# A change to a kernel

A Trainium2 kernel in raw Bass. Each change is traced through the code before it is run; then its result is given, and at the end why.

## The inputs

From the reference program:

~~~python
D_MODEL = 1024
BATCH = 1
SEQ = 512
DEPTH = 2
POOL_GROUPS = 4
POOL_GROUP_DIM = 64
POOL_WINDOWS = (2, 4, 8, 16)
D_POOL = POOL_GROUPS * POOL_GROUP_DIM
D_CONV = 256
CONV_WIDTH = 31
N_HEADS = 8
N_KV_HEADS = 2
HEAD_DIM = 64
D_ATTN = N_HEADS * HEAD_DIM
D_KV = N_KV_HEADS * HEAD_DIM
IDX_HEADS = 8
IDX_DIM = 64
TOPK_MAX = 256
Q_BLOCK = 128
ROPE_THETA = 10000.0
N_BRANCH = 3
IN_SIZES = (D_POOL, 2 * D_CONV, D_ATTN, D_KV, D_KV, IDX_HEADS * IDX_DIM, IDX_DIM, IDX_HEADS, N_BRANCH * D_MODEL)
D_IN = sum(IN_SIZES)
D_FF = 2816
FFN_CONV_WIDTH = 3
LN_EPS = 1e-5
DEEPNORM_ALPHA = (2 * DEPTH) ** 0.25
DEEPNORM_BETA = (8 * DEPTH) ** -0.25
GRID_W = 64
CTX_LEN = 256
N_EVEN = (DEPTH + 1) // 2
N_ODD = DEPTH // 2
EPS = 1e-6
RWKV_HEAD = 64
RWKV_HEADS = (3 * D_MODEL // 4) // RWKV_HEAD
RWKV_W = RWKV_HEADS * RWKV_HEAD
LORA_W = 64
LORA_A = 64
FOUR_GROUPS = 4
FOUR_W = D_MODEL - RWKV_W
FOUR_GROUP_W = FOUR_W // FOUR_GROUPS
MIX_W = RWKV_W + FOUR_W
RWKV_GN_EPS = 64e-5
def setup_inputs(seed=0):
    out = dict(first_inputs(seed))
    for name, value in second_inputs(seed + 1).items():
        if name != "x":
            out[name + "_2"] = value
    return out
def setup_inputs(seed=0):
    import zlib
    import numpy as np
    out = dict(_drawn_inputs(seed))
    spreads = {}
    factors = {'b_in': 4.073,
     'conv_dw_b': 5.036,
     'conv_ln_g': 8.0,
     'conv_ln_b': 8.0,
     'ffn_dw_b': 4.527,
     'ev_w2_2': 5.599,
     'ev_lnx_b_2': 4.477}
    for name, (base, spread) in spreads.items():
        noise = np.random.default_rng([zlib.crc32(name.encode()), seed]).standard_normal(out[name].shape)
        drawn = base * np.exp(spread * noise) if base else spread * noise
        out[name] = __import__('jax').numpy.asarray(drawn.astype(out[name].dtype))
    for name, factor in factors.items():
        out[name] = (out[name] * factor).astype(out[name].dtype)
    return out
~~~

## The kernel

This version passes the check below. Parts that the changes do not touch are left out, as marked.

~~~python
import math
from contextlib import ExitStack, contextmanager
import numpy as np
import concourse.bass as bass
from concourse import mybir
F32 = mybir.dt.float32
F32R = mybir.dt.float32r
I32 = mybir.dt.int32
ALU = mybir.AluOpType
ACT = mybir.ActivationFunctionType
AX_X = mybir.AxisListType.X
P = 128
D = 1024
KD = D // P
L = 512
# ... lines 16 to 19 left out
TAPS = 31
HEADS, HEAD_DIM = 8, 64
TOPK = min(256, L // 4)
QB = L // P
# ... lines 24 to 30 left out
RW_HEADS = 12
# ... lines 32 to 34 left out
CH = 64
NCH = T2 // CH
RET_HEADS = 8
DECAY = math.exp(-0.5)
C_POOL, C_CONV, C_Q, C_K, C_V, C_QI, C_KI, C_WI, C_GATE = 0, 256, 768, 1280, 1408, 1536, 2048, 2112, 2120
PICKED = -3.0e38
FUTURE = -2.0e38
MASKED = -1.0e30
# ... lines 43 to 74 left out
    cut = np.zeros((P, 2, POOL_TAIL))
# ... lines 76 to 136 left out
    sems, held, turn = [], None, 0
# ... lines 138 to 141 left out
def stage(nc, names, ahead=None):
    ctx = ExitStack()
    Used.turn = 1 - Used.turn
    sems = []
    if ahead:
        sems += ahead.sems
        ctx.push(ahead.held)
    sems += [ctx.enter_context(nc.semaphore(f"{n}_{Used.turn}")) for n in names.split()]
    with nc.Block() as block:
        if Used.sems:
            @block.gpsimd
            def _(pool):
                clear(pool, Used.sems)
        yield block, sems
    if Used.held:
        Used.held.close()
    Used.sems, Used.held = sems, ctx
# ... lines 159 to 164 left out
    Used.sems, Used.held = [], None
class Chain:
    def __init__(self, engine, sem):
        self.engine, self.sem, self.count = engine, sem, 0
    def then(self, instruction):
        self.count += 1
        instruction.then_inc(self.sem, 1)
        self.engine.wait_ge(self.sem, self.count)
# ... lines 173 to 181 left out
        done = 0
# ... lines 183 to 217 left out
def layer_norm(nc, x, sq, stats, psum, mean_w, gain, bias, eps, silu=False, parts=None):
# ... lines 219 to 300 left out
class NormEnd:
    NAMES = "norm_scaled norm_shifted norm_rounded rest_dve rest_pool "
    COUNT = 5
    def __init__(self, nc, sems, x, stats, gain, bias, parts):
        self.nc, self.x, self.stats, self.gain, self.bias, self.parts = nc, x, stats, gain, bias, parts
        self.scaled, self.shifted, self.rounded, self.rest_dve, self.rest_pool = sems
    def act(self, act):
        S, x = self.nc.scalar, self.x
# ... lines 309 to 331 left out
    def __init__(self, nc, ctx, name, landing, width, split=2):
        sb = lambda what, n, dt: ctx.enter_context(nc.sbuf_tensor(f"{name}_{what}", [P, n, width], dt))
        self.landing, self.split = landing, split
        self.raw = sb("raw", landing, F32)[:, :, :]
        self.hi, self.lo = [], []
        if split:
            hi, lo = sb("hi", split, F32R), sb("lo", split, F32R)
            self.hi = [hi[:, i, :] for i in range(split)]
            self.lo = [lo[:, i, :] for i in range(split)]
class Ahead:
    turn = 0
    def __init__(self, nc, ring, loads, split=0):
        Ahead.turn = (Ahead.turn + 1) % 3
        self.nc, self.ring, self.loads, self.split = nc, ring, loads, split
        self.held = ExitStack()
        self.sems = [self.held.enter_context(nc.semaphore(f"ahead{Ahead.turn}_landed{i}")) for i in range(ring.landing)]
    def send(self, sp, i):
        for place, view in self.loads[i]:
            sp.dma_start(place(self.ring.raw[:, i, :]), view).then_inc(self.sems[i], 16)
    def width(self, i):
        return sum(math.prod(view.shape[1:]) for _, view in self.loads[i])
    def hi(self, act, i):
        act.wait_ge(self.sems[i], 16 * len(self.loads[i]))
        return self.nc.scalar.activation(self.ring.hi[i][:, 0:self.width(i)], self.ring.raw[:, i, 0:self.width(i)], ACT.Identity)
    def lo(self, i):
        n = self.width(i)
        return self.nc.vector.tensor_tensor(self.ring.lo[i][:, 0:n], self.ring.raw[:, i, 0:n],
                                            self.ring.hi[i][:, 0:n].bitcast(F32), ALU.subtract)
class Products:
    def __init__(self, nc, sems, ring, loads, groups, psum, regions, raw_tiles=(), both=(), ahead=None, pieces=1, need=None):
        self.nc, self.ring, self.loads, self.groups = nc, ring, loads, groups
        n = ring.landing
        self.landed = sems[:n]
        self.hi_done, self.first_lo_done, self.lo_done, self.ready, self.by_act, self.by_dve = sems[n:n + 6]
        self.more = sems[n + 6:]
        self.psum, self.regions, self.need = psum, regions, need
        count, self.lands = [0] * n, []
        for i, parts in enumerate(loads):
            count[i % n] += 16 * len(parts)
            self.lands.append(count[i % n])
        self.width = [sum(math.prod(view.shape[1:]) for _, view in parts) for parts in loads]
        self.last_of = {g[0]: i for i, g in enumerate(groups)}
        self.split_tiles = [t for t in range(len(loads)) if t not in raw_tiles]
        self.split_at = {t: i for i, t in enumerate(self.split_tiles)}
        self.whole = set(raw_tiles) | set(both)
        self.first = min(ring.split, len(self.split_tiles))
        self.sent, self.made = (n, ahead.split) if ahead else (0, 0)
# ... lines 379 to 382 left out
    def names(ring, ahead=None):
        landed = "" if ahead else " ".join(f"weights_landed{i}" for i in range(ring.landing))
        return landed + " hi_done first_lo_done lo_done products_ready evacuated_act evacuated_dve "
    def region(self, g):
        at, width = self.regions[self.region_at[g] % len(self.regions)]
        return self.psum[:, at:at + width]
    def evacuated(self, g, who):
        return sum(x[2] == who for x in self.groups[:g + 1])
# ... lines 391 to 395 left out
    def load(self, sp, start=0, stop=None):
# ... lines 397 to 402 left out
    def send_next(self, sp, ahead):
        n, tiles = self.ring.landing, len(self.loads)
        for i in range(n):
            self.place_free(sp, max(t for t in range(tiles) if t % n == i))
            ahead.send(sp, i)
    def split_hi(self, act, i):
        if i >= len(self.split_tiles) or i < self.made:
            return
        t, n = self.split_tiles[i], self.ring.split
        act.wait_ge(self.landed[t % self.ring.landing], self.lands[t])
        if i >= n:
            act.wait_ge(self.ready, self.last_of[self.split_tiles[i - n]] + 1)
        width, pieces = self.width[t], self.pieces if i == 0 else 1
        for j in range(pieces):
            a, b = width * j // pieces, width * (j + 1) // pieces
            self.nc.scalar.activation(self.ring.hi[i % n][:, a:b], self.ring.raw[:, t % self.ring.landing, a:b], ACT.Identity)\
                .then_inc(self.hi_done, 1)
    def split_before(self, act, g):
        tile = self.groups[g][0]
        if g == 0:
            for i in range(self.ring.split):
                self.split_hi(act, i)
        elif self.groups[g - 1][0] != tile and tile in self.split_at and self.split_at[tile]:
            self.split_hi(act, self.split_at[tile] + self.ring.split - 1)
    def count(self, i):
        return i + 1 - self.made + (self.pieces - 1)
    def wait_lo(self, engine, i):
        if i < self.made:
            return
        if i < self.first:
            engine.wait_ge(self.first_lo_done, self.count(i))
        else:
            engine.wait_ge(self.lo_done, i - self.first + 1)
    def make_lo(self, engine, ops, i, done):
        t, pieces = self.split_tiles[i], self.pieces if i == 0 else 1
        n, width = self.ring.split, self.width[t]
        for j in range(pieces):
            a, b = width * j // pieces, width * (j + 1) // pieces
            engine.wait_ge(self.hi_done, self.count(i) - pieces + j + 1)
            ops.tensor_tensor(self.ring.lo[i % n][:, a:b], self.ring.raw[:, t % self.ring.landing, a:b],
                              self.ring.hi[i % n][:, a:b].bitcast(F32), ALU.subtract).then_inc(done, 1)
    def split_first(self, dve):
        for i in range(self.made, self.first):
            self.make_lo(dve, self.nc.vector, i, self.first_lo_done)
# ... lines 447 to 449 left out
    def multiply(self, pe, g):
        tile, products, who = self.groups[g]
        by_piece = g == 0 and self.pieces > 1
        if g == 0 or self.groups[g - 1][0] != tile:
            if tile in self.whole:
                pe.wait_ge(self.landed[tile % self.ring.landing], self.lands[tile])
            if tile in self.split_at and not by_piece:
                self.wait_lo(pe, self.split_at[tile])
        prior = self.region_at[g] - len(self.regions)
        if prior >= 0 and (g == 0 or self.groups[g - 1][2]):
            before = self.groups[self.finals[prior]][2]
            pe.wait_ge(self.by_act if before == "act" else self.by_dve, self.evacuated(self.finals[prior], before))
        raw = self.ring.raw[:, tile % self.ring.landing, :]
        hi = lo = None
# ... lines 464 to 476 stand in the diff
        return view if width is None else view[:, :, left:left + width]
    return place
def ffn(nc, ring, loads, groups, n_up, thirds, psum, u, cv, hidden, h, col, ahead, norm_of):
    with stage(nc, Products.names(ring, ahead) + NormEnd.NAMES + "step convolved activated multiplied rounded parted", ahead) as (block, sems):
        def need(pe, g, i):
            if i % 3 == 0:
                if g == 0:
                    norm.wait(pe, i // 3)
                elif n_up <= g < n_up + len(thirds):
                    pe.wait_ge(parted, thirds[g - n_up][0] + i // 3 + 1)
        s = Products(nc, sems, ring, loads, groups, psum, [(512 * b, 512) for b in range(8)], ahead=ahead, need=need)
        norm = norm_of(s.more[:NormEnd.COUNT])
        step, convolved, activated, multiplied, rounded, parted = s.more[NormEnd.COUNT:]
# ... lines 490 to 560 left out
def between(nc, pool_in, pool_w, pw, pool_y, conv, o, sq, stats, psum, mean_w, col, parts, ahead):
# ... lines 562 to 565 left out
    V, S = nc.vector, nc.scalar
# ... lines 567 to 639 left out
def merge_and_out(nc, ring, loads, groups, n_merge, psum, gates, early, y3, merged, wo_parts, h, ahead, next_tiles):
    with stage(nc, Products.names(ring, ahead) + "step opened merged rounded rested", ahead) as (block, sems):
# ... lines 642 to 645 left out
        step, opened, merged_, rounded, rested = s.more
# ... lines 647 to 678 left out
        def _(dve):
# ... lines 680 to 684 left out
            for m in range(KD):
                dve.wait_ge(opened, opened_by[m])
                for j in range(3):
                    g = 3 * m + j
                    dve.wait_ge(s.ready, g + 1)
                    nc.vector.tensor_tensor(y3[:, j, :], s.region(g), gates[:, j * KD + m, :], ALU.mult).then_inc(s.by_dve, 1)
                dve.wait_ge(s.by_dve, 3 * m + 3)
                chain.then(nc.vector.tensor_tensor(y3[:, 0, :], y3[:, 0, :], y3[:, 1, :], ALU.add))
                nc.vector.tensor_tensor(merged[:, m, :], y3[:, 0, :], y3[:, 2, :], ALU.add).then_inc(merged_, 1)
                dve.wait_ge(merged_, m + 1)
                if m:
                    rest(m - 1)
            rest(KD - 1)
            for m in range(KD):
# ... lines 699 to 730 stand in the diff
            @block.gpsimd
            def _(pool):
# ... lines 733 to 888 stand in the diff
        s = Products(nc, sems, ring, loads, groups, psum, regions, raw_tiles, both)
        @block.sync
        def _(sp):
            s.load(sp)
        @block.gpsimd
# ... lines 894 to 902 left out
        def _(act):
            for g, group in enumerate(groups):
                s.split_before(act, g)
                if group[2] == "act":
                    act.wait_ge(s.ready, g + 1)
                    evacuate(g, s.region(g)).then_inc(s.by_act, 1)
# ... lines 909 to 919 left out
def dense(nc, offset, n_k, moving, step=256, columns=None, start=True, stop=True):
    def product(k, i, which, part):
        def issue(raw, hi, lo, region):
            at = offset + k * step
            to = region[:, columns[0]:columns[1]] if columns else region
            return nc.tensor.matmul(to, (hi, lo)[which][:, at:at + P], moving(k)[part],
                                    start=start and k == 0 and i == 0, stop=stop and k == n_k - 1 and i == 2)
        return issue
    return [product(k, i, which, part) for k in range(n_k) for i, (which, part) in enumerate(((0, 0), (0, 1), (1, 0)))]
def moving_of(parts):
    return lambda k: (parts[0][:, k, :], parts[1][:, k, :])
# ... lines 931 to 942 left out
def transpose_in(nc, x_tokens, h, psum, ident, x_dram):
    with stage(nc, "x_landed turned taken") as (block, sems):
        x_landed, turned, taken = sems
# ... lines 946 to 968 left out
        positions_landed, step, reduced, cos_arg, made, stored = sems
# ... lines 970 to 997 left out
def first_block_layer(nc, l, w, h, parts, common, psum, rope_dram, columns):
    ident, mean_d, rot64 = common["ident"], common["mean_d"], common["rot64"]
    w_in = layer(w["w_in"], l).rearrange("(k p) n -> p k n", p=P)
# ... lines 1001 to 1028 left out
    col = lambda name, i=0: cols(columns, at[name] + i)
    whole = ExitStack()
    ring = Ring(nc, whole, "weights", 2, KD * P)
    with ExitStack() as ctx:
        sb = lambda name, shape: ctx.enter_context(nc.sbuf_tensor(name, shape, F32))
        gates = sb("gates", [P, 3 * KD, L])
        queries = sb("queries", [P, 8, L])
        q, qi = queries[:, 0:4, :], queries[:, 4:8, :]
        keys = sb("keys", [P, 3, L])
        kd, ki = keys[:, 0:2, :], keys[:, 2, :]
        v = sb("v", [P, QB, P])
        wi = sb("w_idx", [P, QB, 8])
        pool_in = sb("pool_in", [P, 2, L])
        conv = sb("conv", [P, 2, L])
        with ExitStack() as inner:
# ... lines 1044 to 1065 left out
            def by_token(start, n, bias_at, kind):
                loads.append([(block_of(0, KD, n), w_in[:, :, start:start + n])])
                made = []
                for b in range(QB):
                    for k in range(KD + 1):
                        def issue(raw, hi, lo, region, k=k, b=b):
                            out = region[:, b * n:(b + 1) * n]
                            if k == KD:
                                return nc.tensor.matmul(out, ones[:, :], vrow[:, bias_at:bias_at + n], start=False, stop=True)
                            return nc.tensor.matmul(out, h[:, k, b * P:(b + 1) * P], raw[:, k * n:(k + 1) * n],
                                                    start=k == 0, stop=False)
# ... lines 1077 to 1082 left out
            twice(C_K, "k0")
            twice(C_K + 64, "k1")
            twice(C_KI, "ki")
            by_token(C_WI, 8, P, "wi")
            wi_tile = len(loads) - 1
            for i in range(4):
# ... lines 1089 to 1096 stand in the diff
                    "ki": lambda i: ki, "qi": lambda i: qi[:, i, :]}
            bias_of = {"q": "b_q", "k0": "b_k0", "k1": "b_k1", "ki": "b_ki", "qi": "b_qi"}
            roped = [(g, home[kind](i)) for g, (kind, i) in enumerate(what) if kind in home]
            rope_at = {g: n for n, (g, _) in enumerate(roped)}
            done_at = {w_: g for g, w_ in enumerate(what)}
            def evacuate(g, region):
# ... lines 1103 to 1118 left out
            with stage(nc, names) as (block, sems):
                s = Products(nc, sems, ring, loads, groups, psum, [(512 * b, 512) for b in range(6)], (v_tile, wi_tile), pieces=4)
                rows_zeroed, rows_landed, bias_landed, rope_landed, ones_ready, columns_turned, columns_ready, turned, roped_out, step = s.more
                def transfer(engine, start):
                    engine.wait_ge(rows_zeroed, 1)
                    for view, tile, r, to in pieces[start::2]:
                        k, width = view.shape
                        engine.dma_start(rows[r:r + k, tile, to:to + width], view).then_inc(rows_landed, 16)
                @block.sync
                def _(sp):
                    s.load(sp, 0, 2)
                    transfer(sp, 0)
                    sp.dma_start(rope[:, :, :], rope_dram).then_inc(rope_landed, 16)
# ... lines 1132 to 1137 stand in the diff
                @block.tensor
                def _(pe):
                    for g in range(len(groups)):
                        s.multiply(pe, g)
                        if g == 0:
                            pe.wait_ge(rows_landed, 16 * len(pieces))
                            for i in range(3):
                                last = nc.tensor.transpose(rotated[1][:, i * P:(i + 1) * P], rows[:, i, :], ident)
# ... lines 1146 to 1148 left out
                        if g - 1 in rope_at:
                            n = rope_at[g - 1]
                            pe.wait_ge(s.by_act, s.evacuated(g - 1, "act"))
                            if n >= 2:
                                pe.wait_ge(roped_out, n - 1)
                            nc.tensor.matmul(rotated[n % 2], rot64, roped[n][1], start=True, stop=True).then_inc(turned, 1)
# ... lines 1155 to 1164 left out
                def _(dve):
# ... lines 1166 to 1173 left out
                    def turn(n):
                        x = roped[n][1]
                        dve.wait_ge(turned, n + 1)
                        chain.then(nc.vector.tensor_tensor(rope_t[:, n % 2, :], rotated[n % 2], sin, ALU.mult))
                        chain.then(nc.vector.tensor_tensor(x, x, cos, ALU.mult))
                        nc.vector.tensor_tensor(x, x, rope_t[:, n % 2, :], ALU.add).then_inc(roped_out, 1)
# ... lines 1180 to 1191 left out
                    taps, done, between_ropes = 2 * (TAPS + 1), 18, 3
# ... lines 1193 to 1195 left out
                    for n in range(len(roped)):
# ... lines 1197 to 1199 left out
                        done = min(done + between_ropes, taps)
                    for j in range(done, taps):
                        tap(j)
                    for i in range(2):
                        dve.wait_ge(s.by_act, s.evacuated(done_at[("pool", i)], "act"))
                        a, b = sums[:, 0, :], sums[:, 1, :]
                        for half in range(2):
                            ps = slice(64 * half, 64 * half + 64)
# ... lines 1208 to 1214 left out
                            cut = common["pool_cut"][ps, i * POOL_TAIL:(i + 1) * POOL_TAIL]
                            x = pool_in[ps, i, :]
                            other = sums[ps, which, 0:POOL_TAIL]
                            chain.then(nc.vector.tensor_tensor(other, src[:, 0:POOL_TAIL], cut, ALU.mult))
                            chain.then(nc.vector.scalar_tensor_tensor(x[:, POOL_TAIL:], src[:, POOL_TAIL:], 1.0 / win,
                                                                      x[:, POOL_TAIL:], ALU.mult, ALU.subtract))
# ... lines 1221 to 1230 stand in the diff
        ffn_loads = [[(block_of(0, KD, P), wu[:, :, D_FF * part + P * i:D_FF * part + P * i + P])] for i in range(KF) for part in range(2)]
        ffn_loads += [[(block_of(0, b - a, P), wd[:, a:b, P * m:P * m + P])] for m in range(KD) for a, b in thirds]
        with ExitStack() as inner:
            sbi = lambda name, shape: inner.enter_context(nc.sbuf_tensor(name, shape, F32))
            pool_y = sbi("pool_y", [P, 2, L])
            pool_w = sbi("pool_w", [P, 2, 64])
# ... lines 1237 to 1249 left out
            ahead = Ahead(nc, ring, loads, split=1)
# ... lines 1251 to 1254 left out
    with whole, ExitStack() as inner:
        hidden = [inner.enter_context(nc.sbuf_tensor(n, [P, KF, L], F32R)) for n in ("hidden_hi", "hidden_lo")]
        stats = inner.enter_context(nc.sbuf_tensor("stats1", [P, L], F32))[:, :]
        with nc.sbuf_tensor("sq1", [P, KD, L], F32) as sq:
# ... lines 1259 to 1262 left out
        groups = [(i, dense(nc, 0, KD, moving_of(parts), step=P), "act") for i in range(n_up)]
# ... lines 1264 to 1266 left out
        gain, bias = (columns[:, at[n]:at[n] + KD] for n in ("ln1_g", "ln1_b"))
# ... lines 1268 to 1281 left out
    ring = Ring(nc, ctx, "ada", 4, KD * 512, split=0)
    tiles, per_tile = 6 * DEPTH, 512 // P
    made_rows = ctx.enter_context(nc.sbuf_tensor("mod_rows", [P, 2, 512], F32))
    loads, groups = [], []
# ... lines 1286 to 1293 left out
        groups.append((i, [row_product(k) for k in range(KD)], "act"))
# ... lines 1295 to 1297 left out
    def turn(pe, i, s):
        turned, taken = s.more
        pe.wait_ge(s.by_act, i + 1)
        if i >= 2:
            pe.wait_ge(taken, i - 1)
        for c in range(per_tile):
            x = turned_at(i, c)
            last = nc.tensor.matmul(psum[:, x:x + 2], made_rows[:, i % 2, c * P:(c + 1) * P], fold, start=True, stop=True)
        last.then_inc(turned, 1)
# ... lines 1307 to 1315 left out
        turned, taken = s.more
# ... lines 1317 to 1329 left out
        spans, done = [], 1024 - sum(x[0].shape[2] for x in pieces)
# ... lines 1331 to 1333 left out
        lo, hi = spans[0][0], 1024
# ... lines 1335 to 1390 left out
def even_layer(nc, w, h, xc, common, psum, columns, at, mod, coef):
    ident = common["ident"]
    col = lambda name, i=0: cols(columns, at[name] + i)
    spill = lambda name, chunks, tokens=T2: nc.dram_tensor(name + "_spill", [P, chunks, tokens], F32, kind="Internal").ap()
    gates_dram, u_dram, o_dram, xc_dram = spill("gates", 8), spill("mixed", 20), spill("recurrence", RW_PAIRS), spill("context", KD, CTX)
    with ExitStack() as ctx:
        sb = lambda name, shape: ctx.enter_context(nc.sbuf_tensor("second_" + name, shape, F32))
        u = sb("mixed_in", [P, 20, T2])
        with ExitStack() as inner:
            sbi = lambda name, shape: inner.enter_context(nc.sbuf_tensor("second_" + name, shape, F32))
            gated = sbi("gated", [P, 10, T2])
            with ExitStack() as inner2:
                parts = [inner2.enter_context(nc.sbuf_tensor(n, [P, KD, T2], F32R)) for n in ("hn_hi", "hn_lo")]
                with nc.sbuf_tensor("stats_e", [P, T2], F32) as stats:
# ... lines 1405 to 1407 left out
                raw = inner2.enter_context(nc.sbuf_tensor("raw", [P, 2, T2], F32))
                mus = inner2.enter_context(nc.sbuf_tensor("mus", [P, 7, 20], F32))
# ... lines 1410 to 1479 left out
        sb = lambda name, shape: ctx.enter_context(nc.sbuf_tensor("second_" + name, shape, F32))
# ... lines 1481 to 1523 left out
        ps = slice(64 * hf, 64 * hf + 64)
        last = nc.tensor.matmul(out[ps, :], lhsT[ps, :], rhs[ps, :], start=start, stop=stop)
# ... lines 1526 to 1529 left out
class Recurrence:
    NAMES = "nv_ready nv_taken wau_ready wau_taken mr_ready mr_taken s_ready state_ready out_ready o_added "
    COUNT = 10
# ... lines 1533 to 1535 left out
    def __init__(self, nc, sems, i, buf, psum, eye, alone=False):
# ... lines 1537 to 1553 left out
        first = slot_of(self.i, self.starts[g])
# ... lines 1555 to 1623 left out
        b, S = self.buf, self.nc.scalar
# ... lines 1625 to 1667 left out
def rwkv(nc, w, u_dram, o_dram, xc, common, psum, col, at, columns):
    passes = 2 * RW_PAIRS
    with ExitStack() as ctx:
        sb = lambda name, *shape: ctx.enter_context(nc.sbuf_tensor("second_" + name, [P, *shape], F32))
# ... lines 1672 to 1681 left out
        V, S, PE, G = nc.vector, nc.scalar, nc.tensor, nc.gpsimd
# ... lines 1683 to 2045 left out
        sb = lambda name, shape: ctx.enter_context(nc.sbuf_tensor("second_" + name, shape, F32))
# ... lines 2047 to 2117 left out
def over_tokens(nc, offset, parts, split, step=256):
    made = []
# ... lines 2120 to 2124 left out
    loads = [[(block_of(0, KD, width), wo[:, :, width * i:width * (i + 1)])] for i in range(D // width)]
    with ExitStack() as ctx:
        parts = [ctx.enter_context(nc.sbuf_tensor(f"y{n}_{part}", [P, KD, n], F32R)) for part in ("hi", "lo")]
        split_chunks(nc, [y[:, i, :] for i in range(KD)], parts)
        groups = [(m // per, over_tokens(nc, (m % per) * P, parts, split, step=width), "act") for m in range(KD)]
        ring = Ring(nc, ctx, f"out{n}", 2, KD * width)
# ... lines 2131 to 2134 left out
        sb = lambda name, shape: ctx.enter_context(nc.sbuf_tensor("second_" + name, shape, F32))
# ... lines 2136 to 2301 left out
                    def weigh(hd):
                        dve.wait_ge(decay_ready, hd + 1)
                        if hd >= 2:
                            dve.wait_ge(o_ready, hd - 1)
                        for c in range(6):
                            n = hd * 6 + c
                            dve.wait_ge(scores_ready, n + 1)
                            if c < 2:
                                factor = far[:, hd % 2, P * (1 - c):P * (1 - c) + L]
                            else:
                                factor = near[:, hd % 2, P * (5 - c):P * (5 - c) + L]
                            nc.vector.tensor_tensor(weighed[:, hd % 2, c, :], scores(n), factor, ALU.mult).then_inc(weighted_ready, 1)
# ... lines 2314 to 2342 left out
        sb = lambda name, shape: ctx.enter_context(nc.sbuf_tensor("second_" + name, shape, F32))
# ... lines 2344 to 2374 left out
        V, S = nc.vector, nc.scalar
# ... lines 2376 to 2426 left out
        sb = lambda name, shape, dt=F32: ctx.enter_context(nc.sbuf_tensor(name, shape, dt))
        psum = ctx.enter_context(nc.psum_tensor("psum", [P, 8 * 512], F32))
# ... lines 2429 to 2432 left out
        common = {n: table[:, CONST_AT[n][0]:sum(CONST_AT[n])] for n in COMMON}
# ... lines 2434 to 2470 left out
~~~

## The check

Each version is built for the chip and then run in the instruction-level simulator with its race detector on. The run must end, and the outputs must be finite and agree with the reference within bounds. A version can fail by a data race, a semaphore race, a deadlock, NaN or inf, wrong values, a read of memory that it has not written, or a refusal by the build. The simulator fills memory that was never written with NaN and refuses most reads of bytes that still belong to an earlier tile. The race detector takes semaphore waits and drains, with what follows from them, as order. Queue order serves between TensorE's matmuls and transposes, except in the row-tile case below; on another engine it does not order a compute instruction's write after an earlier compute instruction's read, whatever the distance. It also counts as data races, when nothing orders them, two engines on one PSUM bank and 32-partition quadrant, reads included; two matmuls from different row tiles of one tiling mode into one bank and quadrant; and two Pool instructions in which different Q7 cores both read or both write the same 16 partitions, the cores being counted from each operand's start partition. A wait on an engine's compute instruction covers its earlier compute instructions. Most reads of SBUF or PSUM bytes last written under another tensor's name are refused, padding included.

## Change 1, to the kernel above

~~~diff
--- before.py
+++ after.py
@@ -464,13 +464,29 @@
         if tile in self.split_at:
             i = self.split_at[tile] % self.ring.split
             hi, lo = self.ring.hi[i], self.ring.lo[i]
-        for i, issue in enumerate(products):
+        last = self.issue(pe, g, products, 0, raw, hi, lo, by_piece)
+        last.then_inc(self.ready, 1)
+    def multiply_part(self, pe, g, part, parts):
+        tile, products, who = self.groups[g]
+        if part == 0:
+            self.wait_lo(pe, self.split_at[tile])
+            prior = g - len(self.regions)
+            if prior >= 0:
+                pe.wait_ge(self.by_act, self.evacuated(prior, "act"))
+        i = self.split_at[tile] % self.ring.split
+        n = len(products)
+        a, b = n * part // parts, n * (part + 1) // parts
+        last = self.issue(pe, g, products[a:b], a, None, self.ring.hi[i], self.ring.lo[i], False)
+        if part == parts - 1:
+            last.then_inc(self.ready, 1)
+    def issue(self, pe, g, products, first, raw, hi, lo, by_piece):
+        for i, issue in enumerate(products, first):
             if by_piece and i * self.pieces % len(products) < self.pieces:
                 pe.wait_ge(self.first_lo_done, i * self.pieces // len(products) + 1)
             if self.need:
                 self.need(pe, g, i)
             last = issue(raw, hi, lo, self.region(g))
-        last.then_inc(self.ready, 1)
+        return last
 def block_of(at, k, n, left=0, width=None):
     def place(slot):
         view = slot[:, at:at + k * n].rearrange("p (k n) -> p k n", k=k)
@@ -699,32 +715,37 @@
                 g = n_merge + m
                 dve.wait_ge(s.ready, g + 1)
                 nc.vector.scalar_tensor_tensor(h[:, m, :], h[:, m, :], ALPHA, s.region(g), ALU.mult, ALU.add).then_inc(s.by_dve, 1)
-GATES_WHILE_PICKING = (0, 3, 4, 4)
-GATES_AFTER_HEAD = ((), (5,), (5,), (5,))
-def attention(nc, q, kd, qi, ki, v, wi, o, psum, common, ring, loads, groups, evacuate):
+LATE_GATES = 14
+GATE_PARTS = 8
+PARTS_WHILE_PICKING = (0, 20, 28, 32)
+def attention(nc, q, kd, qi, ki, v, wi, o, psum, common, ring, loads, groups, evacuate, ahead):
     ident = common["ident"]
     with ExitStack() as ctx:
         sb = lambda name, shape: ctx.enter_context(nc.sbuf_tensor(name, shape, F32))
         relu = sb("relu", [P, 2, L])
         score = sb("score", [P, L])
-        left_out = score
+        left_out = sb("left_out", [P, L])
+        top8 = sb("top8", [P, 8])
         prob = sb("prob", [P, HEADS, L])
         prob_t = sb("prob_t", [P, 2, QB, 4, P])
-        top8 = sb("top8", [P, 8])
         stat = sb("stat", [P, 3, HEADS])
         names = ("logits_ready logits_taken weighted step scores_ready scores_taken max_ready "
                  "exp_ready normed turned turned_taken pv_ready o_taken")
-        places, g = {}, 0
-        for b in range(QB):
-            for place, count in [("pick", GATES_WHILE_PICKING[b])] + [(h, 1) for h in GATES_AFTER_HEAD[b]]:
-                places[b, place] = range(g, g + count)
-                g += count
-        assert g == len(groups)
-        with stage(nc, Products.names(ring) + names) as (block, sems):
-            s = Products(nc, sems, ring, loads, groups, psum, [(2 * 512, 512), (3 * 512, 512)])
+        places = [(b, h) for b in range(QB) for h in [-1] * (b > 0) + list(range(HEADS + 3))]
+        parts_at, done = {}, 0
+        for b, h in places:
+            count = PARTS_WHILE_PICKING[b] if h < 0 else 1 if h < HEADS else 0
+            parts_at[b, h] = range(done, done + count)
+            done += count
+        assert done == GATE_PARTS * len(groups)
+        with stage(nc, Products.names(ring, ahead) + names, ahead) as (block, sems):
+            s = Products(nc, sems, ring, loads, groups, psum, [(4 * 512, 512), (5 * 512, 512)], ahead=ahead)
             (logits_ready, logits_taken, weighted, step, scores_ready, scores_taken, max_ready,
              exp_ready, normed, turned, turned_taken, pv_ready, o_taken) = s.more
             bank = lambda b, n=512: psum[:, b * 512:b * 512 + n]
+            score_bank = lambda n, width: bank(n % 2, width)
+            logit_bank = lambda n, width: bank(2 + n % 2, width)
+            half_of = lambda h: slice(64 * (h % 2), 64 * (h % 2) + 64)
             @block.sync
             def _(sp):
                 s.load(sp)
@@ -733,156 +754,155 @@
                 s.split_lo(pool)
             @block.tensor
             def _(pe):
-                def logits(b, h, idx):
-                    ps = slice(64 * (h % 2), 64 * (h % 2) + 64)
-                    if h < 2:
-                        pe.wait_ge(scores_taken, (b - 1) * HEADS + HEADS - 1 + h)
-                    else:
-                        pe.wait_ge(logits_taken, idx - 1)
-                    nc.tensor.matmul(bank(idx % 2, (b + 1) * P), qi[ps, h // 2, b * P:(b + 1) * P],
+                def scores(b, h):
+                    n, ps = b * HEADS + h, half_of(h)
+                    if n >= 2:
+                        pe.wait_ge(scores_taken, n - 1)
+                    nc.tensor.matmul(score_bank(n, (b + 1) * P), q[ps, h // 2, b * P:(b + 1) * P],
+                                     kd[ps, h // 4, 0:(b + 1) * P], start=True, stop=True).then_inc(scores_ready, 1)
+                def logits(b, i):
+                    n, h = (b - 1) * HEADS + i, i ^ 1
+                    ps = half_of(h)
+                    if n >= 2:
+                        pe.wait_ge(logits_taken, n - 1)
+                    nc.tensor.matmul(logit_bank(n, (b + 1) * P), qi[ps, h // 2, b * P:(b + 1) * P],
                                      ki[ps, 0:(b + 1) * P], start=True, stop=True).then_inc(logits_ready, 1)
-                def scores(b, h):
-                    n = b * HEADS + h
-                    ps = slice(64 * (h % 2), 64 * (h % 2) + 64)
-                    if h >= 2:
-                        pe.wait_ge(scores_taken, n - 1)
-                    elif b:
-                        pe.wait_ge(logits_taken, (b - 1) * HEADS + HEADS - 1 + h)
-                    nc.tensor.matmul(bank(n % 2, (b + 1) * P), q[ps, h // 2, b * P:(b + 1) * P],
-                                     kd[ps, h // 4, 0:(b + 1) * P], start=True, stop=True).then_inc(scores_ready, 1)
                 def turn(b, h):
                     n = b * HEADS + h
                     pe.wait_ge(normed, n + 1)
-                    if n >= 2:
-                        pe.wait_ge(turned_taken, n - 1)
-                    for s in range(b + 1):
-                        last = nc.tensor.transpose(psum[:, (4 + n % 2) * 512 + s * P:(4 + n % 2) * 512 + (s + 1) * P],
-                                                   prob[:, h, s * P:(s + 1) * P], ident)
+                    if n >= 1:
+                        pe.wait_ge(turned_taken, n)
+                    for s_ in range(b + 1):
+                        last = nc.tensor.transpose(bank(6)[:, s_ * P:(s_ + 1) * P], prob[:, h, s_ * P:(s_ + 1) * P], ident)
                     last.then_inc(turned, 1)
                 def values(b, n):
                     done = 2 * b + n
                     pe.wait_ge(turned_taken, b * HEADS + 4 * n + 4)
-                    if done >= 2:
-                        pe.wait_ge(o_taken, done - 1)
-                    for e in range(2):
-                        for s in range(b + 1):
-                            last = nc.tensor.matmul(psum[64 * e:64 * e + 64, (6 + done % 2) * 512:(6 + done % 2) * 512 + 2 * P],
-                                                    v[:, s, 64 * n:64 * n + 64], prob_t[:, n, s, e::2, :],
-                                                    start=s == 0, stop=s == b)
+                    if done >= 1:
+                        pe.wait_ge(o_taken, done)
+                    for s_ in range(b + 1):
+                        for e in range(2):
+                            last = nc.tensor.matmul(bank(7, 2 * P)[64 * e:64 * e + 64, :], v[:, s_, 64 * n:64 * n + 64],
+                                                    prob_t[:, n, s_, e::2, :], start=s_ == 0, stop=s_ == b)
                     last.then_inc(pv_ready, 1)
-                idx = 0
-                for b in range(QB):
-                    if b:
-                        for h in range(HEADS):
-                            logits(b, h, idx)
-                            idx += 1
-                    for g in places[b, "pick"]:
-                        s.multiply(pe, g)
-                    for h in range(HEADS + 3):
-                        if h < HEADS:
-                            scores(b, h)
-                        if h >= 3:
-                            turn(b, h - 3)
-                            if (h - 3) % 4 == 3:
-                                values(b, (h - 3) // 4)
-                        for g in places.get((b, h), ()):
-                            s.multiply(pe, g)
+                def ahead_of(b, h):
+                    scores(b, h)
+                    if b + 1 < QB:
+                        logits(b + 1, h)
+                ahead_of(0, 0)
+                for b, h in places:
+                    if h < 0:
+                        ahead_of(b, 0)
+                    elif h + 1 < HEADS:
+                        ahead_of(b, h + 1)
+                    for part in parts_at[b, h]:
+                        s.multiply_part(pe, part // GATE_PARTS, part % GATE_PARTS, GATE_PARTS)
+                    if h >= 3:
+                        turn(b, h - 3)
+                    if h in (7, HEADS + 2):
+                        values(b, h // HEADS)
             @block.scalar
             def _(act):
-                idx = 0
                 taken = 0
-                def take_groups(until):
+                def take_gates(stop):
                     nonlocal taken
-                    while taken < until:
-                        if taken:
-                            s.split_before(act, taken)
+                    while GATE_PARTS * (taken + 1) <= stop:
                         act.wait_ge(s.ready, taken + 1)
                         evacuate(taken, s.region(taken)).then_inc(s.by_act, 1)
+                        s.split_hi(act, taken + ring.split)
                         taken += 1
-                for i in range(ring.split):
-                    s.split_hi(act, i)
-                for b in range(QB):
-                    if b:
-                        for h in range(HEADS):
-                            act.wait_ge(logits_ready, idx + 1)
-                            if idx >= 2:
-                                act.wait_ge(weighted, idx - 1)
-                            nc.scalar.activation(relu[:, idx % 2, 0:(b + 1) * P], bank(idx % 2, (b + 1) * P), ACT.Relu,
-                                                 scale=(HEAD_DIM * HEADS) ** -0.5).then_inc(logits_taken, 1)
-                            idx += 1
-                    if b:
-                        take_groups(places[b, "pick"].stop)
-                    def exp(h):
-                        act.wait_ge(max_ready, b * HEADS + h + 1)
-                        x = prob[:, h, 0:(b + 1) * P]
-                        nc.scalar.activation(x, x, ACT.Exp, bias=stat[:, 0, h:h + 1], accum_out=stat[:, 1, h:h + 1])\
-                            .then_inc(exp_ready, 1)
-                    def take(h):
-                        n = b * HEADS + h
-                        act.wait_ge(turned, n + 1)
-                        if b and h % 4 == 0:
-                            act.wait_ge(pv_ready, 2 * (b - 1) + h // 4 + 1)
-                        nc.scalar.activation(prob_t[:, h // 4, 0:b + 1, h % 4, :],
-                                             bank(4 + n % 2, (b + 1) * P).rearrange("p (s n) -> p s n", n=P), ACT.Identity)\
-                            .then_inc(turned_taken, 1)
-                    for h in range(HEADS + 3):
-                        if h < HEADS:
-                            exp(h)
-                        if h >= 3:
-                            take(h - 3)
-                        if places.get((b, h - 1)):
-                            take_groups(places[b, h - 1].stop)
+                def rectify(b, i):
+                    n = (b - 1) * HEADS + i
+                    act.wait_ge(logits_ready, n + 1)
+                    if n >= 2:
+                        act.wait_ge(weighted, n - 1)
+                    nc.scalar.activation(relu[:, n % 2, 0:(b + 1) * P], logit_bank(n, (b + 1) * P), ACT.Relu,
+                                         scale=(HEAD_DIM * HEADS) ** -0.5).then_inc(logits_taken, 1)
+                def exp(b, h):
+                    act.wait_ge(max_ready, b * HEADS + h + 1)
+                    x = prob[:, h, 0:(b + 1) * P]
+                    nc.scalar.activation(x, x, ACT.Exp, bias=stat[:, 0, h:h + 1], accum_out=stat[:, 1, h:h + 1])\
+                        .then_inc(exp_ready, 1)
+                def take(b, h):
+                    n = b * HEADS + h
+                    act.wait_ge(turned, n + 1)
+                    if b and h % 4 == 0:
+                        act.wait_ge(pv_ready, 2 * (b - 1) + h // 4 + 1)
+                    nc.scalar.activation(prob_t[:, h // 4, 0:b + 1, h % 4, :],
+                                         bank(6, (b + 1) * P).rearrange("p (s n) -> p s n", n=P), ACT.Identity)\
+                        .then_inc(turned_taken, 1)
+                for b, h in places:
+                    if 0 <= h < HEADS:
+                        if b + 1 < QB:
+                            rectify(b + 1, h)
+                        exp(b, h)
+                    if h >= 3:
+                        take(b, h - 3)
+                    if (b, h) == (0, 0):
+                        for i in range(ring.split):
+                            s.split_hi(act, i)
+                    take_gates(parts_at[b, h].stop if h < 0 else parts_at[b, h].start)
+                take_gates(GATE_PARTS * len(groups))
             @block.vector
             def _(dve):
-                s.split_first(dve)
                 chain = Chain(dve, step)
-                idx = 0
-                for b in range(QB):
+                def weigh(b, i):
+                    n, S, h = (b - 1) * HEADS + i, (b + 1) * P, i ^ 1
+                    dve.wait_ge(logits_taken, n + 1)
+                    if i == 0:
+                        made = nc.vector.tensor_scalar(score[:, 0:S], relu[:, n % 2, 0:S], wi[:, b, h:h + 1], None, ALU.mult)
+                    else:
+                        dve.wait_ge(weighted, n)
+                        made = nc.vector.scalar_tensor_tensor(score[:, 0:S], relu[:, n % 2, 0:S], wi[:, b, h:h + 1],
+                                                              score[:, 0:S], ALU.mult, ALU.add)
+                    made.then_inc(weighted, 1)
+                def pick(b):
                     S = (b + 1) * P
+                    dve.wait_ge(weighted, b * HEADS)
+                    diag = score[:, b * P:S]
+                    chain.then(nc.vector.tensor_tensor(diag, diag, common["future"], ALU.add))
+                    for _ in range(TOPK // 8):
+                        chain.then(nc.vector.max(top8[:, :], score[:, 0:S]))
+                        chain.then(nc.vector.match_replace(score[:, 0:S], top8[:, :], score[:, 0:S], PICKED))
+                    chain.then(nc.vector.tensor_scalar(left_out[:, 0:S], score[:, 0:S], -2.5e38, MASKED, ALU.is_gt, ALU.mult))
+                def peak(b, h):
+                    n, S = b * HEADS + h, (b + 1) * P
+                    dve.wait_ge(scores_ready, n + 1)
                     if b:
-                        for h in range(HEADS):
-                            dve.wait_ge(logits_taken, idx + 1)
-                            if h == 0:
-                                made = nc.vector.tensor_scalar(score[:, 0:S], relu[:, idx % 2, 0:S], wi[:, b, 0:1], None, ALU.mult)
-                            else:
-                                made = nc.vector.scalar_tensor_tensor(score[:, 0:S], relu[:, idx % 2, 0:S], wi[:, b, h:h + 1],
-                                                                      score[:, 0:S], ALU.mult, ALU.add)
-                            made.then_inc(weighted, 1)
-                            idx += 1
-                            dve.wait_ge(weighted, idx)
-                        diag = score[:, b * P:S]
-                        chain.then(nc.vector.tensor_tensor(diag, diag, common["future"], ALU.add))
-                        for _ in range(TOPK // 8):
-                            chain.then(nc.vector.max(top8[:, :], score[:, 0:S]))
-                            chain.then(nc.vector.match_replace(score[:, 0:S], top8[:, :], score[:, 0:S], PICKED))
-                        chain.then(nc.vector.tensor_scalar(left_out[:, 0:S], score[:, 0:S], -2.5e38, MASKED, ALU.is_gt, ALU.mult))
-                    else:
-                        chain.then(nc.vector.tensor_copy(left_out[:, 0:P], common["masked"]))
-                    def peak(h):
-                        n = b * HEADS + h
-                        dve.wait_ge(scores_ready, n + 1)
-                        if b:
-                            dve.wait_ge(turned, n - HEADS + 1)
-                        nc.vector.scalar_tensor_tensor(prob[:, h, 0:S], bank(n % 2, S), HEAD_DIM ** -0.5, left_out[:, 0:S],
-                                                       ALU.mult, ALU.add).then_inc(scores_taken, 1)
-                        dve.wait_ge(scores_taken, n + 1)
-                        nc.vector.tensor_reduce(stat[:, 0, h:h + 1], prob[:, h, 0:S], AX_X, ALU.max, negate=True)\
-                            .then_inc(max_ready, 1)
-                    def norm(h):
-                        dve.wait_ge(exp_ready, b * HEADS + h + 1)
-                        chain.then(nc.vector.reciprocal(stat[:, 2, h:h + 1], stat[:, 1, h:h + 1]))
-                        nc.vector.tensor_scalar(prob[:, h, 0:S], prob[:, h, 0:S], stat[:, 2, h:h + 1], None, ALU.mult)\
-                            .then_inc(normed, 1)
-                    for h in range(HEADS + 2):
+                        dve.wait_ge(turned, n - HEADS + 1)
+                    nc.vector.scalar_tensor_tensor(prob[:, h, 0:S], score_bank(n, S), HEAD_DIM ** -0.5, left_out[:, 0:S],
+                                                   ALU.mult, ALU.add).then_inc(scores_taken, 1)
+                    dve.wait_ge(scores_taken, n + 1)
+                    nc.vector.tensor_reduce(stat[:, 0, h:h + 1], prob[:, h, 0:S], AX_X, ALU.max, negate=True)\
+                        .then_inc(max_ready, 1)
+                def norm(b, h):
+                    S = (b + 1) * P
+                    dve.wait_ge(exp_ready, b * HEADS + h + 1)
+                    chain.then(nc.vector.reciprocal(stat[:, 2, h:h + 1], stat[:, 1, h:h + 1]))
+                    nc.vector.tensor_scalar(prob[:, h, 0:S], prob[:, h, 0:S], stat[:, 2, h:h + 1], None, ALU.mult)\
+                        .then_inc(normed, 1)
+                def take_values(b, n):
+                    done = 2 * b + n
+                    dve.wait_ge(pv_ready, done + 1)
+                    nc.vector.tensor_copy(o[:, 2 * n:2 * n + 2, b * P:(b + 1) * P],
+                                          bank(7, 2 * P).rearrange("p (c n) -> p c n", c=2)).then_inc(o_taken, 1)
+                chain.then(nc.vector.tensor_copy(left_out[:, 0:P], common["masked"]))
+                for b, h in places:
+                    if h < 0:
+                        pick(b)
+                        take_values(b - 1, 1)
+                    elif h < HEADS + 2:
                         if h < HEADS:
-                            peak(h)
+                            peak(b, h)
+                            if b + 1 < QB:
+                                weigh(b + 1, h)
+                        if (b, h) == (0, 0):
+                            s.split_first(dve)
                         if h >= 2:
-                            norm(h - 2)
-                    for n in range(2):
-                        done = 2 * b + n
-                        dve.wait_ge(pv_ready, done + 1)
-                        nc.vector.tensor_copy(o[:, 2 * n:2 * n + 2, b * P:S],
-                                              bank(6 + done % 2, 2 * P).rearrange("p (c n) -> p c n", c=2)).then_inc(o_taken, 1)
+                            norm(b, h - 2)
+                        if h == HEADS + 1:
+                            take_values(b, 0)
+                take_values(QB - 1, 1)
 def product_stage(nc, ring, loads, groups, psum, regions, evacuate, also_pe=None, also_dve=None,
                   also_act=None, more="", raw_tiles=(), both=()):
     with stage(nc, Products.names(ring) + more) as (block, sems):
@@ -1089,8 +1109,9 @@
                 chunk(C_QI + P * i, "qi", i)
             by_token(C_V, P, 0, "v")
             v_tile = len(loads) - 1
-            late = sum(GATES_WHILE_PICKING) + sum(len(x) for x in GATES_AFTER_HEAD)
-            early = 3 * KD - late
+            early = 3 * KD - LATE_GATES
+            gate_loads = [[(block_of(0, KD, P), w_in[:, :, C_GATE + P * i:C_GATE + P * (i + 1)])] for i in range(early, 3 * KD)]
+            gate_tiles = Ahead(nc, ring, gate_loads)
             for i in range(early):
                 chunk(C_GATE + P * i, "gate", i)
             home = {"q": lambda i: q[:, i, :], "k0": lambda i: kd[:, 0, :], "k1": lambda i: kd[:, 1, :],
@@ -1132,6 +1153,7 @@
                     sp.dma_start(vrow[:, 0:P], b_in[C_V:C_V + P].rearrange("(o p) -> o p", o=1)).then_inc(bias_landed, 16)
                     sp.dma_start(vrow[:, P:P + 8], b_in[C_WI:C_WI + 8].rearrange("(o p) -> o p", o=1)).then_inc(bias_landed, 16)
                     s.load(sp, 2)
+                    s.send_next(sp, gate_tiles)
                 @block.gpsimd
                 def _(pool):
                     s.split_lo(pool)
@@ -1221,10 +1243,10 @@
                             chain.then(nc.vector.tensor_tensor(x[:, 0:POOL_TAIL], other, x[:, 0:POOL_TAIL], ALU.subtract))
         o = sb("o", [P, 4, L])
         with ExitStack() as inner:
-            loads = [[(block_of(0, KD, P), w_in[:, :, C_GATE + P * i:C_GATE + P * (i + 1)])] for i in range(early, 3 * KD)]
-            groups = [(i, dense(nc, 0, KD, moving_of(parts), step=P), "act") for i in range(late)]
-            attention(nc, q, kd, qi, ki, v, wi, o, psum, common, ring, loads, groups,
-                      lambda g, region: nc.scalar.activation(gates[:, early + g, :], region, ACT.Identity, bias=col("b_gate", early + g)))
+            groups = [(i, dense(nc, 0, KD, moving_of(parts), step=P), "act") for i in range(LATE_GATES)]
+            attention(nc, q, kd, qi, ki, v, wi, o, psum, common, ring, gate_loads, groups,
+                      lambda g, region: nc.scalar.activation(gates[:, early + g, :], region, ACT.Identity, bias=col("b_gate", early + g)),
+                      gate_tiles)
         wu = layer(w["w_up"], l).rearrange("(k p) n -> p k n", p=P)
         wd = layer(w["w_down"], l).rearrange("(k p) n -> p k n", p=P)
         thirds = ((0, 8), (8, 15), (15, 22))
~~~

### Trace

1. Hunks in order.
- `multiply` now calls a shared `issue`. New `multiply_part` issues one eighth of a group and increments `ready` on the last part.
- `attention`: `left_out` becomes its own [P, 512] tensor. PSUM banks: scores 0/1, logits 2/3, gates 4/5, transposes 6, values 7. The stage takes `ahead`.
- Tensor queue: scores and next-block logits run one head ahead, with gate parts between.
- Scalar and vector queues are rebuilt over `places`; logits run in head order `i ^ 1`.
- `first_block_layer`: 14 late gates, `gate_loads`, `Ahead(nc, ring, gate_loads)`, `s.send_next(sp, gate_tiles)`.

2. Do the counts agree? Parts are b=0: 8, b=1: 20+8, b=2: 28+8, b=3: 32+8, total 112 = 8*14, so the assert holds. The old late count was 11+3 = 14, so early stays 10. Each group has 24 products, 3 per part. Part 0 gets `first=0`. The start flag sits in `dense` at k=0, i=0 and the stop flag at k=7, i=2, so slicing keeps both. `by_piece` is False and `need` is None, so `issue` adds no wait.

3. Are the ring hand-over semaphores sound? `Products.names(ring, ahead)` gives no landed names, and `stage` puts `ahead.sems` first, so `sems[:2]` are the two ahead semaphores. `send` adds 16 per part, and `lands` is 16, 16, 32, 32 and so on. `sent` is 2 and `made` is 0. The previous stage's `Used.sems` does not hold them, so the clear at the start of the attention block leaves them alone. `send_next` calls `place_free` on the last tile of each landing slot before overwriting it. The bodies of `place_free` and `load` are left out. Tensor `raw` is the same `ring` tensor in both stages, so the name does not change.

4. Could three `Ahead` objects clash in name? The turn is modulo 3. The gate object lives until the stage after attention closes `Used.held`; the printed next one is created for `between`. At most neighbouring turns overlap here, and they differ.

5. First trips. PE issues scores(0,0), logits(1,0), scores(0,1), logits(1,1), then part 0 with `first_lo_done >= 1`. DVE copies `left_out`, runs peak(0,0) and weigh(1,0), then `split_first` waiting for `hi_done`. ACT runs rectify(1,0), exp(0,0), then `split_hi` 0 and 1. exp needs `max_ready` 1, which DVE gives before `split_first`; nothing is circular. PE at (0,1) needs `scores_taken >= 1` and `logits_taken >= 1`, both given. At (0,3), turn(0,0) needs `normed` 1, from DVE at (0,2). ACT at (0,3) needs `max_ready` 4, whose scores(0,3) was issued at PE place (0,2).

6. End of block 0. PE at (0,7) issues turn(0,4) and values(0,0), needing `turned_taken` 4, given by take(0,3) at ACT (0,6). At (0,10) values(0,1) needs `turned_taken` 8 and `o_taken` 1. take(0,7) follows turn(0,7), issued just before; DVE gives `o_taken` at (0,9). `take_values(0, 1)` stands at DVE (1,-1) and needs `pv_ready` 2, already issued by PE.

7. Can the gates lock PE against ACT? ACT at (0,8) takes group 0 (start 8) and makes hi 2. PE at (1,-1) issues parts 8 to 27: groups 1, 2 and half of 3. Group 3 needs `by_act` 2 and lo 3, hence hi 3. ACT at (1,-1) has stop 28, takes groups 1 and 2, making hi 3 and 4. Group 3 ends with part 31 at PE (1,3), and ACT takes it at (1,4). Group 4 starts at PE (1,4), needing `by_act` 3 and lo 4, already enabled. Middle: (2,-1) is parts 36 to 63, and ACT takes groups 4 to 7 there. Group 8 is parts 64 to 71, taken at (2,8), enabling hi 10. Last: (3,-1) is parts 72 to 103, groups 9 to 12, with stop 104; group 13 needs hi 13, made when group 11 is taken, and it is taken at (3,8). `split_hi` returns for i >= 14. No cycle appears.

8. PSUM banks. Scores n waits `scores_taken >= n-1`, so the read of n-2 is over. Logits do the same with `logits_taken`. Gates wait `evacuated(g-2)`. Bank 6 waits `turned_taken >= n`. Bank 7 waits `o_taken >= done`. No two engines share a bank without order. Row tiles: score bank n%2 always comes from half h%2; logits bank 2+n%2 always from the opposite half. Each of these banks sees one row tile only. That is what `h = i ^ 1` preserves.

9. Does interleaving e inside s_ in `values` break accumulation? Both e chains are open in bank 7, but on partitions 0-63 and 64-127. The Trainium skill's PSUM page states that `first_mm` clears the bank only in the quadrants written, so neither start clears the other's bits. Scores and logits interleaved with open gate groups use other banks.

10. SBUF write-after-read on DVE. `left_out` is rewritten by pick(b) after peak(b-1,7) read it; peak waits on its own `scores_taken`. `score` is rewritten by weigh(b+1,0) after pick read it, and `chain.then` waited. weigh with i > 0 waits `weighted >= n`, the previous sum. pick waits `weighted >= 8b`, all eight heads. `relu[n%2]` is rewritten after `weighted >= n-1`. `prob[:, h]` is rewritten after `turned >= n-7`. `prob_t` half n is rewritten after `pv_ready` of the previous block, tested at h%4 == 0. `stat` rows follow `exp_ready`, `max_ready` and the chain.

11. First reads of `left_out`: the copy writes columns 0:128 for b=0, and pick writes 0:S before peaks of that block. The copy is chain-waited.

12. Values: the matmul head h and `wi[:, b, h:h + 1]` both use i^1, so only summation order changes. A near tie in the top-k could flip through rounding, a small risk.

13. Space, in bytes: gates 49152, queries 16384, keys 6144, v 2048, wi 128, pool_in 4096, conv 4096, o 8192, ring 24576, h 16384, parts 32768, relu 4096, score 2048, left_out 2048, prob 16384, prob_t 16384, top8 and stat 128: 205056. The usable space is about 208 KiB, leaving about 7800 for constants and columns, whose sizes are left out. The growth is 2048, and the total cannot be closed.

14. Weighing: no race, cycle or unwritten read follows from the printed lines. The riskiest new access is PE writing gate groups in parts into a bank that ACT evacuates; `pe.wait_ge(self.by_act, self.evacuated(prior, "act"))` closes it. The residue is the space total and the hidden `place_free`. The forecast is a pass, with a refusal for space as the main alternative.

Verdict before the run: it passes the check (chance of passing: 80 in 100).

### Result

The version passed the check. It also gave the right result on a Trainium2 chip.

## Why change 1 passed

A near version deadlocked:

~~~text
DeadlockException: Deadlock detected!
simulate(): machine quiescent with 56 timeline(s) still parked — deadlock:
  core 0 I-2141: parked on SemWait { wait: SyncWait { sync_type: semaphore, id: 143, ant_name: Some("hi_done_1"), wait_mode: sem_ge_imm, wait_value: Some(3), wait_reg: None }, receive_overhead_ns: 35 }
  core 0 I-2171: parked on SemWait { wait: SyncWait { sync_type: semaphore, id: 144, ant_name: Some("first_lo_done_1"), wait_mode: sem_ge_imm, wait_value: Some(1), wait_reg: None }, receive_overhead_ns: 29 }
[cut]
~~~

From that version to this one:

~~~diff
--- before.py
+++ after.py
@@ -890,6 +890,4 @@
                 for b, h in places:
                     if h < 0:
-                        if b == 1:
-                            s.split_first(dve)
                         pick(b)
                         take_values(b - 1, 1)
@@ -899,4 +897,6 @@
                             if b + 1 < QB:
                                 weigh(b + 1, h)
+                        if (b, h) == (0, 0):
+                            s.split_first(dve)
                         if h >= 2:
                             norm(b, h - 2)
~~~

The riskiest point is where the first gate operands are split. PE issues `ahead_of(0, 0)` and then, at place (0, 0), `ahead_of(0, 1)` and part 0. Part 0 runs `self.wait_lo(pe, self.split_at[tile])`, a wait for `first_lo_done` of 1, which only DVE's `split_first` increments. PE has issued only two score products by then, so DVE can pass peak(0, 0) and peak(0, 1), but peak(0, 2) needs `scores_ready` 3, which stands behind part 0.

`if (b, h) == (0, 0): s.split_first(dve)` comes before that. It needs `hi_done` from ACT, which runs `split_hi` at (0, 0) after rectify(1, 0) and exp(0, 0). Those need the already issued products and peak(0, 0), so the loop is open.

The near version called `split_first` at b == 1, after all of block 0. The message shows `first_lo_done_1` parked at 1, likely PE in part 0. `hi_done_1` parked at 3 is likely the splitter of tile 2, since `split_hi(act, taken + ring.split)` makes hi 2 only once group 0 is ready. The deciding rule comes from the code: each queue runs in order, so a wait's increment must not stand behind something that the waiting queue issues later.

The trace in hindsight. Step 5 decided it: it places `split_first` after peak(0, 0) and weigh(1, 0) and checks that `exp` needs only `max_ready` 1. Step 7's group and part counts recount correctly.

Step 8 is false in "That is what `h = i ^ 1` preserves": with h = i each logits bank would also see one row tile. The swap puts each logits product on the half opposite to the score product issued just before it.

Steps 3, 13 and 14 leaned on left-out parts: `place_free`, `load` and the space total. The pass settles those doubts for the simulator and build, and the chip run gave the right result; it also settles step 12's near ties for the tested inputs.

To carry over. When work is interleaved into another engine's in-order queue, find the first wait it adds and check that the increment's producer can be reached using only what the waiting queue has already issued.
